# A change to a kernel

A Trainium2 kernel in Tile. Each change is traced through the code before it is run; then its result is given, and at the end why.

## The inputs

From the reference program:

~~~python
D_MODEL = 1024
BATCH = 1
SEQ = 256
DEPTH = 1
GRID_W = 64
CTX_LEN = 256
N_HEADS_M = 4
HEAD_DIM_M = 128
W_M = N_HEADS_M * HEAD_DIM_M
N_HEADS_H = 4
HEAD_DIM_H = 128
W_H = N_HEADS_H * HEAD_DIM_H
CONV_K = 3
CHUNK_M = 64
CHUNK_H = 32
N_EXPERTS = 32
TOP_K = 4
D_EXPERT = D_MODEL
SWIGLU_LIMIT = 7.0
SWIGLU_ALPHA = 1.702
MOE_BLOCK = 256
EPS = 1e-6
SPLIT_SIZES = (2 * W_M, W_M, W_M, W_H, W_H, W_H, 2 * W_H, D_MODEL, D_MODEL, 4 * N_HEADS_M)
SPLIT_POINTS = tuple(np.cumsum(SPLIT_SIZES)[:-1].tolist())
N_IN = int(sum(SPLIT_SIZES))
kernel_name = 'hybrid_mlstm_hgrn2_moe_dit'
_drawn_inputs = setup_inputs
def setup_inputs(seed: int = 0) -> dict:
    key = jax.random.key(seed)
    ks = jax.random.split(key, 32)
    nrm = jax.random.normal
    D, F, E, H = D_MODEL, D_EXPERT, N_EXPERTS, N_HEADS_M
    i_bias = 0.1 * nrm(ks[10], (DEPTH, 2, H))
    f_bias = 3.0 + 3.0 * jax.random.uniform(ks[11], (DEPTH, 2, H))
    b_in = jnp.concatenate([0.02 * nrm(ks[12], (DEPTH, N_IN - 4 * H)),
                            jnp.concatenate([i_bias, f_bias], axis=1).reshape(DEPTH, 4 * H)], axis=-1)
    return {
        'x': nrm(ks[0], (BATCH, SEQ, D)),
        'c': nrm(ks[1], (BATCH, D)),
        'ctx': nrm(ks[2], (BATCH, CTX_LEN, D)),
        'c_ctx': nrm(ks[3], (D,)),
        'w_ada': 0.5 * D ** -0.5 * nrm(ks[4], (DEPTH, D, 6 * D)),
        'b_ada': 0.02 * nrm(ks[5], (DEPTH, 6 * D)),
        'norm_mix_pre': 1.0 + 0.05 * nrm(ks[6], (DEPTH, D)),
        'norm_mix_post': 1.0 + 0.05 * nrm(ks[7], (DEPTH, D)),
        'norm_ffn_pre': 1.0 + 0.05 * nrm(ks[8], (DEPTH, D)),
        'norm_ffn_post': 1.0 + 0.05 * nrm(ks[9], (DEPTH, D)),
        'w_in': D ** -0.5 * nrm(ks[13], (DEPTH, D, N_IN)),
        'b_in': b_in,
        'conv_w': (CONV_K * CONV_K) ** -0.5 * nrm(ks[14], (DEPTH, CONV_K, CONV_K, 2 * W_M)),
        'lb_raw': 0.1 * nrm(ks[15], (DEPTH + 1, 2, W_H)),
        'm_norm': 1.0 + 0.05 * nrm(ks[16], (DEPTH, W_M)),
        'h_norm': 1.0 + 0.05 * nrm(ks[17], (DEPTH, W_H)),
        'w_pa': W_M ** -0.5 * nrm(ks[18], (DEPTH, W_M, D)),
        'w_pb': W_H ** -0.5 * nrm(ks[19], (DEPTH, W_H, D)),
        'w_out': D ** -0.5 * nrm(ks[20], (DEPTH, D, D)),
        'w_router': D ** -0.5 * nrm(ks[21], (DEPTH, D, E)),
        'b_router': 0.01 * nrm(ks[22], (DEPTH, E)),
        'w_gu': D ** -0.5 * nrm(ks[23], (DEPTH, E, D, 2 * F)),
        'b_gu': 0.02 * nrm(ks[24], (DEPTH, E, 2 * F)),
        'w_dn': F ** -0.5 * nrm(ks[25], (DEPTH, E, F, D)),
        'b_dn': 0.02 * nrm(ks[26], (DEPTH, E, D)),
    }
def setup_inputs(seed=0):
    import zlib
    import numpy as np
    out = dict(_drawn_inputs(seed))
    spreads = {}
    factors = {'norm_ffn_post': 3.786, 'lb_raw': 8.0, 'b_router': 4.083, 'b_gu': 8.0, 'b_dn': 8.0}
    for name, (base, spread) in spreads.items():
        noise = np.random.default_rng([zlib.crc32(name.encode()), seed]).standard_normal(out[name].shape)
        drawn = base * np.exp(spread * noise) if base else spread * noise
        out[name] = __import__('jax').numpy.asarray(drawn.astype(out[name].dtype))
    for name, factor in factors.items():
        out[name] = (out[name] * factor).astype(out[name].dtype)
    return out
~~~

## The kernel

This version passes the check below. Parts that the changes do not touch are left out, as marked.

~~~python
from contextlib import ExitStack
import concourse.bass as bass
import concourse.tile as tile
from concourse import mybir
from concourse._compat import with_exitstack
F32 = mybir.dt.float32
F32R = mybir.dt.float32r
BF = mybir.dt.bfloat16
I32 = mybir.dt.int32
U32 = mybir.dt.uint32
AF = mybir.ActivationFunctionType
OP = mybir.AluOpType
AX = mybir.AxisListType
PSUM = bass.MemoryType.PSUM
P = 128
D = 1024
KB = 8
T = 256
NTOK = 512
# ... lines 20 to 27 left out
MQ, MK, MV, MO = 0, 512, 1024, 1536
HQ, HI, HG, HF = 2048, 2560, 3072, 3584
# ... lines 30 to 54 left out
def layer_kernel(ctx: ExitStack, tc, x, c, ctxt, c_ctx, w_ada, b_ada, n_mix_pre, n_mix_post, n_ffn_pre,
                 n_ffn_post, w_in, b_in, conv_w, lb_raw, m_norm, h_norm, w_pa, w_pb, w_out, w_router,
# ... lines 57 to 59 left out
    w_ada, b_ada, w_in, b_in, conv_w = w_ada[0], b_ada[0], w_in[0], b_in[0], conv_w[0]
# ... lines 61 to 65 left out
    def pool(name, space=None, stack=ctx):
        kw = {} if space is None else {"space": space}
        return stack.enter_context(tc.tile_pool(name=name, bufs=1, reuse_waits="tile", **kw))
# ... lines 69 to 72 left out
    ident = cp.tile([P, P], F32, name="ident")
# ... lines 74 to 85 left out
    nwt = [cp.tile([P, w], F32, name=f"nwt{i}") for i, w in enumerate((1,) * 12 + (16,) * 2 + (2,) * 4)]
# ... lines 87 to 90 left out
    B_ADA, N_PRE, B_IN, N_FFN = 0, 48, 56, 108
    CONV, LB, MN, HN = 0, 72, 88, 92
    g2n = keep.tile([P, D], F32, name="g2n")
    xr = keep.tile([P, 4 * D], F32, name="xr")
    x1, h2 = (xr[:, i * 2 * D:(i + 1) * 2 * D].rearrange("p (c d) -> p c d", c=2) for i in range(2))
    hmh = keep.tile([P, 4 * 512], F32, name="hmh")
    h_m, h_h = (hmh[:, i * D:(i + 1) * D].rearrange("p (c f) -> p c f", c=2) for i in range(2))
# ... lines 98 to 100 left out
    psm = pst.enter_context(tc.tile_pool(name="psm", bufs=1, space=PSUM, side="right", reuse_waits="tile"))
# ... lines 102 to 109 left out
    cols = fs.tile([P, 116], F32, name="cols")
    cols2 = fs.tile([P, 96], F32, name="cols2")
    xl = fx.tile([P, KB, NTOK], F32R, name="xl")
    xh = fxh.tile([P, KB, NTOK], F32R, name="xh", tag="c8")
    fps = ExitStack()
    fp = pool("fp", stack=fps)
    qT = fp.tile([P, HM, T], F32, name="qT")
    kT = fp.tile([P, HM, NTOK], F32, name="kT")
    img = [fp.tile([P, 6, 66], F32, name=f"img{i}") for i in range(2)]
    cim = fp.tile([P, 258], F32, name="cim")
    msk = fp.tile([P, NCONST - C_CM], F32, name="msk")
    cmask = msk[:, 0:256].rearrange("p (d t) -> p d t", d=2)
    lmask = msk[:, 256:].rearrange("p (n t) -> p n t", t=32)
    mgb = fp.tile([P, 2], F32, name="mgb")
    wmg = fp.tile([P, KB, 16], F32, name="wmg")
    bvi = fp.tile([P, 2, 512], F32, name="bvi")
    shc = fp.tile([P, 2, KB], F32, name="shc")
    scc = fp.tile([P, 2, KB], F32, name="scc")
    lb = fp.tile([P, 8], F32, name="lb")
    olb = fp.tile([P, 8], F32, name="olb")
    nb = fp.tile([P, 8], F32, name="nb")
# ... lines 131 to 136 stand in the diff
    sp = pool("sp", stack=st)
    rows = sp.tile([P, P], F32, name="rows")
    rowc = bgu[0:16, 0:P]
# ... lines 140 to 155 stand in the diff
    nc.gpsimd.dma_start(rows[108:116], n_ffn_pre[0].rearrange("(a b) -> a b", b=P))
    nc.gpsimd.dma_start(rows2[0:72], conv_w.rearrange("i j (a b) -> (i j a) b", b=P))
    nc.gpsimd.dma_start(rows2[72:88], lb_raw.rearrange("l d (a b) -> (l d a) b", b=P))
    nc.gpsimd.dma_start(rows2[88:92], m_norm[0].rearrange("(a b) -> a b", b=P))
    nc.gpsimd.dma_start(rows2[92:96], h_norm[0].rearrange("(a b) -> a b", b=P))
    for t_ in (mgb, ada_sb, cs):
        nc.vector.memset(t_, 0.0)
    for i in range(2):
        nc.gpsimd.memset(img[i], 0.0)
    nc.gpsimd.memset(cim, 0.0)
    def ada_load(c0, k):
        w = raw_tile()
        nc.sync.dma_start(w, w_ada[k * P:(k + 1) * P, c0:c0 + 2048])
        return w
    def ada_mm(bank, w, k):
        for j in range(4):
            nc.tensor.matmul(bank[32 * j:32 * j + 32, :], cs[:, k, :], w[:, 512 * j:512 * j + 512],
                             start=(k == 0), stop=(k == KB - 1), skip_group_check=True)
    def mm_bank():
        return pmm.tile([P, 512], F32, name="mm", tag="mm", bufs=3)
    def half(w_, k0, nk, c0, n):
        def load():
            w = raw_tile()
            nc.sync.dma_start(w.rearrange("p (k f) -> p k f", f=n),
                              w_[k0 * P:(k0 + nk) * P, c0:c0 + n].rearrange("(k p) f -> p k f", p=P))
            return w
        return load
    n_split = [0]
    def split_tiles():
        n_split[0] += 1
        return [(ring0, ring1)[n_split[0] % 2].tile([P, 2048], F32R, name="wp", tag=t) for t in ("wh", "wl")]
    def split(w, eng):
        hi, lo = split_tiles()
        nc.scalar.copy(hi, w)
        eng.tensor_tensor(lo, w, hi.bitcast(F32), op=OP.subtract)
        return hi, lo
    def mm3(o, ls, rs, late):
        n = len(ls)
        for i, (a, b) in enumerate(((0, 0), (0, 1), (1, 0)) if late == 0 else ((0, 0), (1, 0), (0, 1))):
            for k in range(n):
                nc.tensor.matmul(o, ls[k][a], rs[k][b], start=(i + k == 0), stop=(i == 2 and k == n - 1))
    tc_ = psm.tile([P, 16], F32, name="tc_", tag="tr", bufs=1)
    nc.tensor.transpose(tc_, rowc, ident[0:16, 0:16])
    nc.vector.tensor_copy(csig[:, 1], tc_)
    nc.scalar.activation(csig[:, 0], csig[:, 1], AF.Sigmoid)
    nc.vector.tensor_mul(cs[:, :, 0:2], csig[:, 1].rearrange("p (r k) -> p k r", k=KB),
                         csig[:, 0].rearrange("p (r k) -> p k r", k=KB))
    def columns():
        tcol = psm.tile([P, 116], F32, name="tcol", tag="tr", bufs=1)
        nc.tensor.transpose(tcol, rows[0:116], ident[0:116, 0:116])
        nc.vector.tensor_copy(cols, tcol)
        nc.vector.tensor_scalar(nb, cols[:, B_IN + HF // P:B_IN + HF // P + 8], -1.0, None, op0=OP.mult)
    def bounds():
        tcol2 = psm.tile([P, 96], F32, name="tcol2", tag="O", bufs=1)
        nc.tensor.transpose(tcol2, rows2[0:96], ident[0:96, 0:96])
        nc.vector.tensor_copy(cols2, tcol2)
        nc.vector.tensor_sub(lb, cols2[:, LB:LB + 8], cols2[:, LB + 8:LB + 16])
        nc.scalar.activation(olb, lb, AF.Sigmoid, scale=-1.0)
        nc.scalar.activation(lb, lb, AF.Sigmoid)
    def rstd_begin(dst, src, n):
        w = dst.shape[-1]
        a, t = (nwt.pop()[:, 0:w] for _ in range(2))
        nc.vector.tensor_scalar(a, src, -0.5 / n, -0.5 * EPS, op0=OP.mult, op1=OP.add)
        nc.scalar.activation(dst, src, AF.Ln, bias=eps, scale=1.0 / n)
        ex = nc.scalar.activation(dst, dst, AF.Exp, scale=-0.5)
        def finish():
            nc.vector.tensor_mul(t, dst, dst)
            nc.vector.tensor_mul(t, t, a)
            nc.vector.scalar_tensor_tensor(dst, t, 1.5, dst, op0=OP.add, op1=OP.mult)
            return ex
        return finish
    def rstd_of(dst, src, n):
        return rstd_begin(dst, src, n)()
    tps = []
# ... lines 230 to 238 left out
    def normalised(toks, r, junk):
        sl = ss[:, 2 * r:2 * r + 2]
        sq = [nc.scalar.activation(junk, toks[:, i], AF.Square, accum_out=sl[:, i:i + 1]) for i in range(2)]
        with exp_table(sq):
            ex = rstd_of(sl, sl, D)
        for i in range(2):
            nc.vector.tensor_scalar(toks[:, i], toks[:, i], sl[:, i:i + 1], None, op0=OP.mult)
        return ex
    def tokens_T(toks):
        for i in range(2):
            for g in range(2):
                tp = psm.tile([P, 4, P], F32, name="tp", tag="A", bufs=2)
                for k in range(4):
                    tps.append(nc.tensor.transpose(tp[:, k], toks[:, i, (4 * g + k) * P:(4 * g + k + 1) * P], ident))
                dst = xs[:, 4 * g:4 * g + 4, i * P:(i + 1) * P]
                if g == 0:
# ... lines 255 to 285 stand in the diff
    hexp = []
    estack = []
    def step(n=1):
        for _ in range(n):
            while work:
                try:
                    next(work[0])
                    break
                except StopIteration:
                    work.pop(0)
    def blocks_T(n, *evac, late=0):
        def run(hi, lo):
            h3, l3 = (a.rearrange("p (k f) -> p k f", k=KB) for a in (hi, lo))
            for j, ev in enumerate(evac):
                def blk(j=j, ev=ev):
                    b = mm_bank()
                    cs_ = slice(j * P, (j + 1) * P)
                    mm3(b[:, 0:n], [(h3[:, k, cs_], l3[:, k, cs_]) for k in range(KB)],
                        [(xh[:, k, 0:n], xl[:, k, 0:n]) for k in range(KB)], late)
                    ev(b)
                yield blk
        return run
    def blocks_N(ev):
        def run(hi, lo):
            h3, l3 = (a.rearrange("p (k f) -> p k f", k=KB) for a in (hi, lo))
            for i in range(2):
                def blk(i=i):
                    b = mm_bank()
                    for c2 in range(2):
                        ts_ = slice((2 * i + c2) * P, (2 * i + c2 + 1) * P)
                        mm3(b[:, c2 * 256:(c2 + 1) * 256], [(xh[:, k, ts_], xl[:, k, ts_]) for k in range(KB)],
# ... lines 317 to 330 left out
    hq_ = hg2.enter_context(tc.tile_pool(name="hq_", bufs=1, side="right", reuse_waits="tile"))
# ... lines 332 to 343 left out
    def ev_hq(j):
        def ev(b):
            sg = hq_.tile([P, T], F32, name="sg", tag="sg", bufs=2)
            with after([cex]):
                sig.append(nc.scalar.activation(sg, b[:, 0:T], AF.Sigmoid, bias=bi(HQ + j * P)))
            nc.vector.scalar_tensor_tensor(hqT[:, j], b[:, 0:T], bi(HQ + j * P), sg, op0=OP.add, op1=OP.mult)
        return ev
    def ev_hf(r):
        def ev(b):
            if r % 4 < 2:
                sig.append(nc.scalar.activation(lf[r], b, AF.Sigmoid, bias=bi(HF + r * P)))
                sig.append(nc.scalar.activation(kk[r], b, AF.Sigmoid, bias=nb[:, r:r + 1], scale=-1.0))
# ... lines 356 to 358 left out
    def ev_hi(cc):
        def ev(b, i):
            nc.vector.tensor_add(hi_sb[:, 2 * i:2 * i + 2, cc * 256:(cc + 1) * 256], b.rearrange("p (c f) -> p c f", c=2),
                                 bvi[:, 1:2, cc * 256:(cc + 1) * 256].to_broadcast([P, 2, 256]))
# ... lines 363 to 366 left out
    def last_heads():
        sg2 = []
        with after(hexp):
            for r in (2, 6, 3, 7):
                sg2.append(nc.scalar.activation(kk[r], lf[r], AF.Sigmoid, scale=-1.0))
                sg2.append(nc.scalar.activation(lf[r], lf[r], AF.Sigmoid))
        estack.append(exp_table(sg2))
# ... lines 374 to 376 left out
    def hgrn_head(h):
        q = hqT[:, h]
        rl = (h, 4 + h)
        A = hq_.tile([P, 2, T], F32, name="A", tag="A_", bufs=1)
        nc.vector.tensor_tensor_scan(A[:, 0], scm[0], lf[rl[0]][:, 0:T], 0.0, OP.mult, OP.add)
        nc.vector.tensor_tensor_scan(A[:, 1, ::-1], scm[1][:, ::-1], lf[rl[1]][:, 0:T][:, ::-1], 0.0, OP.mult, OP.add)
# ... lines 383 to 386 left out
        nc.vector.tensor_tensor_scan(G[:, 0, 0:T - 1][:, ::-1], one, lf[rl[0]][:, T + 1:NTOK][:, ::-1], 0.0, OP.mult, OP.add)
        nc.vector.tensor_tensor_scan(G[:, 1, 1:T], one, lf[rl[1]][:, T:NTOK - 1], 0.0, OP.mult, OP.add)
        hexp.append(nc.scalar.activation(G, G, AF.Exp))
        for d in range(2):
            nc.gpsimd.tensor_tensor(G[:, d], G[:, d], kk[rl[d]][:, T:NTOK], op=OP.mult)
        X = xr[:, 0:14 * T].rearrange("p (d l t) -> p d l t", d=2, t=T)
        Y = hq_.tile([P, 2, 4, P], F32, name="Y", tag="Y", bufs=1)
        q2 = q.rearrange("p (c t) -> p c t", c=2)
        ks = hq_.tile([P, T], F32, name="ks", tag="ks", bufs=1)
        nc.gpsimd.tensor_tensor(ks, kk[rl[0]][:, 0:T], kk[rl[1]][:, 0:T], op=OP.add)
        yield
        for d in range(2):
            qh, kh = (1, 0) if d == 0 else (0, 1)
            for li, B in enumerate(LEVELS):
                a4 = A[:, d].rearrange("p (n u b) -> p n u b", u=2, b=B)
                x4 = X[:, d, li].rearrange("p (n u b) -> p n u b", u=2, b=B)
                n = T // (2 * B)
                ref = a4[:, :, 0, B - 1:B] if d == 0 else a4[:, :, 1, 0:1]
                ref = ref.to_broadcast([P, n, B])
                nc.vector.tensor_sub(x4[:, :, qh], a4[:, :, qh], ref)
                nc.vector.tensor_sub(x4[:, :, kh], ref, a4[:, :, kh])
            hexp.append(nc.scalar.activation(X[:, d], X[:, d], AF.Exp))
# ... lines 409 to 411 left out
            hexp.append(nc.scalar.activation(Y[:, d, 0:2], A[:, d].rearrange("p (c t) -> p c t", c=2), AF.Exp))
            hexp.append(nc.scalar.activation(Y[:, d, 2], A[:, d, last * P:(last + 1) * P], AF.Exp, bias=end))
            hexp.append(nc.scalar.activation(Y[:, d, 3], A[:, d, first * P:(first + 1) * P], AF.Exp, scale=-1.0, bias=end))
# ... lines 415 to 418 left out
        for d in range(2):
            qh, kh = (1, 0) if d == 0 else (0, 1)
            kc = kk[rl[d]][:, 0:T]
            for li, B in enumerate(LEVELS):
                x4 = X[:, d, li].rearrange("p (n u b) -> p n u b", u=2, b=B)
# ... lines 424 to 428 left out
        tr = psm.tile([P, 2, 2, P], F32, name="trh", tag="tr", bufs=1)
        for d in range(2):
            for ch in range(2):
                nc.tensor.transpose(tr[:, d, ch], G[:, d, ch * P:(ch + 1) * P], ident)
        kt = hq_.tile([P, 2, 2, P], F32, name="kt", tag="kt", bufs=1)
        nc.scalar.activation(kt, tr, AF.Identity)
        hs = slice(h * P, (h + 1) * P)
        yield
        so = psm.tile([P, 2, P], F32, name="so", tag="O", bufs=1)
# ... lines 438 to 444 left out
        for ch in range(2):
            blk = pts[:, 3 * ch]
            xl_ = lambda d, li, a, n: X[:, d, li, ch * P + a:ch * P + a + n]
# ... lines 448 to 457 left out
        for ch in range(2):
            db = psm.tile([P, NTERM, 32], F32, name="db", tag="A", bufs=2)
            for tm in range(NTERM):
                for j in range(4):
                    a = ch * P + 32 * j
                    if tm < NTERM - 1:
                        l_ = r_ = X[:, tm % 2, 2 + tm // 2, a:a + 32]
                    else:
                        l_, r_ = ks[:, a:a + 32], q[:, a:a + 32]
# ... lines 467 to 470 left out
            nc.vector.tensor_reduce(ds_, dm.rearrange("p n t -> p t n"), AX.X, OP.add)
            for j in range(4):
                sl = slice(32 * j, 32 * j + 32)
                nc.vector.tensor_copy(pt[sl, 3 * ch, sl], ds_[sl])
        yield
        for ch in range(2):
            o = psm.tile([P, P], F32, name="ho_", tag="O", bufs=1)
# ... lines 478 to 482 left out
    def ev_conv(blk, with_ctx):
        wcol = lambda t: cols2[:, CONV + 8 * t + blk:CONV + 8 * t + blk + 1]
        def ev(b):
            im = img[blk % 2]
            nc.scalar.activation(im[:, 1:5, 1:65], b[:, 0:T].rearrange("p (r w) -> p r w", w=64), AF.Identity,
                                 bias=bi(blk * P))
            y = kT[:, blk - 4] if with_ctx else qT[:, blk]
            y3 = y[:, 0:T].rearrange("p (r w) -> p r w", w=64)
            for t in range(9):
                src = im[:, t // 3:t // 3 + 4, t % 3:t % 3 + 64]
                if t == 0:
                    nc.vector.tensor_scalar(y3, src, wcol(t), None, op0=OP.mult)
                else:
                    nc.vector.scalar_tensor_tensor(y3, src, wcol(t), y3, op0=OP.mult, op1=OP.add)
            if with_ctx:
                nc.scalar.activation(cim[:, 1:257], b[:, T:NTOK], AF.Identity, bias=bi(blk * P))
                for t in range(3):
                    src = cim[:, t:t + T]
                    if t == 0:
                        nc.vector.tensor_scalar(y[:, T:NTOK], src, wcol(3 + t), None, op0=OP.mult)
                    else:
                        nc.vector.scalar_tensor_tensor(y[:, T:NTOK], src, wcol(3 + t), y[:, T:NTOK], op0=OP.mult,
                                                       op1=OP.add)
        return ev
    R36 = 36
    M = {}
    def mlstm_pool():
# ... lines 510 to 512 left out
        M["one"] = one1[0:R36].to_broadcast([R36, NTOK])
        for n in ("gi", "gf", "ga", "gb"):
            M[n] = mp.tile([R36, NTOK], F32, name=n + "_", tag=n + "_")
        M["gcol"] = mp.tile([P, 8, R36], F32, name="gcol")
    def gates():
# ... lines 518 to 520 left out
        b = mm_bank()
# ... lines 522 to 530 left out
        mm3(b, [(wz[:, k], wzl[:, k]) for k in range(KB)], [(xh[:, k], xl[:, k]) for k in range(KB)], 0)
        swap = lambda a: a.rearrange("p (h t) -> p h t", h=2)[:, ::-1, :]
        halves = lambda a: a.rearrange("p (h t) -> p h t", h=2)
        for dst, base, col in ((gi, 0, 0), (gf, 64, 1)):
            nc.scalar.activation(halves(dst[0:4]), swap(b[base:base + 4, :]), AF.Identity)
            nc.scalar.activation(dst[32:36], b[base + 32:base + 36, :], AF.Identity)
            nc.vector.tensor_scalar(dst, dst, mgb[0:R36, col:col + 1], None, op0=OP.add)
# ... lines 538 to 541 left out
        nc.vector.scalar_tensor_tensor(gf, gf, 0.0, ga_, op0=OP.min, op1=OP.subtract)
        nc.vector.tensor_tensor_scan(gb_[0:4], cone[0:4], gf[0:4], 0.0, OP.mult, OP.add)
        nc.vector.tensor_tensor_scan(gb_[32:36, ::-1], cone[32:36], gf[32:36, ::-1], 0.0, OP.mult, OP.add)
# ... lines 545 to 548 left out
        nc.vector.scalar_tensor_tensor(gb_, gb_, -1.0, ga_, op0=OP.mult, op1=OP.subtract)
        nc.vector.tensor_scalar(ga_, ga_, -1.0, None, op0=OP.mult)
        yield
        tg = psm.tile([P, 8, R36], F32, name="tg", tag="tr", bufs=1)
        for i, src in enumerate((gi, gb_)):
            for ch in range(4):
                nc.tensor.transpose(tg[:, 4 * i + ch], src[:, ch * P:(ch + 1) * P], ident[0:R36, 0:R36])
        nc.scalar.activation(gcol[:, 0:4], tg[:, 0:4], AF.Identity)
        nc.scalar.activation(gcol[:, 4:8], tg[:, 4:8], AF.Exp)
    def silu_qk():
        sg = hq_.tile([P, 2, NTOK], F32, name="csg", tag="Y")
        n_ = 0
        for h in range(HM):
            for a, n, sc in ((qT[:, h], T, float(P) ** -0.5), (kT[:, h], NTOK, None)):
                g = sg[:, n_ % 2, 0:n]
                n_ += 1
                sig.append(nc.scalar.activation(g, a, AF.Sigmoid))
# ... lines 566 to 569 left out
    def ev_v(cc):
        def ev(b, i):
            bv = bvi[:, 0:1, cc * 256:(cc + 1) * 256].rearrange("p o (h d) -> p o h d", d=P)
            for c2 in range(2):
                nc.vector.tensor_add(v_sb[:, 2 * i + c2, 2 * cc:2 * cc + 2, 0:P],
# ... lines 575 to 582 left out
    def mlstm_head(h):
        mp, ga_ = M["mp"], M["ga"]
        sA = psm.tile([P, 2, T], F32, name="sA", tag="A", bufs=2)
        sB = psm.tile([P, 2, T], F32, name="sB", tag="A", bufs=2)
# ... lines 587 to 590 left out
        mb = psm.tile([P, 2, T], F32, name="mb", tag="tr", bufs=1)
        for d in range(2):
            lat = slice(T, NTOK) if d == 0 else slice(0, T)
            r = 32 * d + h
            nc.tensor.matmul(mb[:, d], ident[0:R36, r:r + 1].to_broadcast([R36, P]), ga_[:, lat], start=True, stop=True)
# ... lines 596 to 598 left out
        for d in range(2):
            nc.vector.tensor_tensor(nx[:, d, 0:3:2], nm[:, d].rearrange("p (c t) -> p c t", c=2),
                                    cmask[:, d:d + 1].to_broadcast([P, 2, P]), op=OP.add)
            nc.vector.tensor_copy(nx[:, d, 1], nm[:, d, (1 - d) * P:(2 - d) * P])
        yield
        W = []
        for d in range(2):
            wt = mp.tile([P, 7, P], F32, name="wt", tag=f"wt{d}", bufs=1)
            for ch in range(2):
                exps.append(nc.scalar.activation(wt[:, 2 * ch:2 * ch + 2], nm[:, d].rearrange("p (c t) -> p c t", c=2),
                                                 AF.Exp, bias=g_col(d, 0, True, ch, h)))
            lo, hi = ((4, 6), (6, 7)) if d == 0 else ((4, 5), (5, 7))
            for ch, (a, z) in enumerate((lo, hi)):
                exps.append(nc.scalar.activation(wt[:, a:z], nx[:, d, a - 4:z - 4], AF.Exp, bias=g_col(d, 0, False, ch, h)))
# ... lines 613 to 620 left out
            W.append(wt)
        yield
        for tch in range(2):
            o = psm.tile([P, 2, P + 1], F32, name="mo_", tag="O", bufs=1)
            for d in range(2):
# ... lines 626 to 631 left out
                for n, (blk, vch) in enumerate(terms):
# ... lines 633 to 642 left out
            nc.vector.scalar_tensor_tensor(dst, o[:, 1, 0:P], dn2[:, 1:2], dst, op0=OP.mult, op1=OP.add)
# ... lines 644 to 646 left out
    def late_pool():
        hg2.close()
        L["stack"] = ExitStack()
        lp = L["pool"] = L["stack"].enter_context(tc.tile_pool(name="late", bufs=1, side="right", reuse_waits="tile"))
# ... lines 651 to 653 left out
        L["ga"], L["gb"] = (xr[:, i * 2 * D:(i + 1) * 2 * D].rearrange("p (k t) -> p k t", t=T) for i in range(2))
        L["g1n"] = lp.tile([P, D], F32, name="g1n")
        L["hj"] = ada_sb[:, 0]
    def ada_rest():
# ... lines 658 to 660 left out
        for hf in range(2):
            b = mm_bank()
            for k in range(KB):
                ada_mm(b, ada_load(2048 + 2048 * hf, k), k)
                step(1)
            nc.vector.tensor_add(ada_sb[:, hf], ada_sb[:, hf], b)
    def router_columns():
        t = psm.tile([P, 4, P], F32, name="s2t", tag="tr", bufs=1)
        ji = lambda a: a.rearrange("p (j i) -> p j i", j=2)
        for hf, rows_, dst in ((0, slice(64, 128, 32), s2c), (1, slice(0, 64, 32), a2c)):
            for i in range(4):
                nc.tensor.transpose(t[:, i], ada_sb[:, hf, i * P:(i + 1) * P], ident)
            nc.vector.tensor_copy(ji(dst), t[:, :, rows_].rearrange("p i j -> p j i"))
        nc.vector.scalar_tensor_tensor(a2c, a2c, 1.0, cols[:, N_FFN:N_FFN + KB], op0=OP.add, op1=OP.mult)
        b = psm.tile([P, E], F32, name="sbp", tag="tr", bufs=1)
        for k in range(KB):
            nc.tensor.matmul(b, s2c[:, k:k + 1].to_broadcast([P, P]), wr_sb[:, k], start=(k == 0), stop=(k == KB - 1))
        nc.vector.tensor_add(br_sb, br_sb, b)
        nc.vector.tensor_tensor(wr_sb, wr_sb, a2c[:, :, None].to_broadcast([P, KB, E]), op=OP.mult)
    def ada_rows():
        router_columns()
        dr = tc.dram_tile([8, 512], F32, name="dr")
        for hf in range(2):
            nc.sync.dma_start(dr[4 * hf:4 * hf + 4, :], ada_sb[0:P:32, hf])
        for i, dst, vec in ((0, L["g1n"], n_mix_post[0]), (3, g2n, n_ffn_post[0])):
            nc.sync.dma_start(dst, bass.AP(tensor=dr.tensor, offset=dr.offset + 1024 * i, ap=[[0, P], [1, D]]))
            nrm = M["mp"].tile([P, D], F32, name="nrm", tag="wt1")
            nc.sync.dma_start(nrm, bcast_rows(vec, D))
            nc.vector.tensor_mul(dst, dst, nrm)
    def ev_gate(n, c0, blk):
        def ev(b):
            nc.scalar.activation(L[n][:, blk], b[:, 0:T], AF.Identity, bias=bi(c0 + blk * P))
        return ev
# ... lines 694 to 705 stand in the diff
    mv_ = [(win(MV + 256 * cc), blocks_N(ev_v(cc))) for cc in range(2)]
    def to_hgrn():
        silu_qk()
        estack.append(exp_table(sig))
        for r in (0, 4, 1, 5):
            log_f(r)
    def first_heads():
        work.extend(hgrn_head(h) for h in (0, 1))
    def to_last():
        step(100)
        last_heads()
    def to_mlstm():
        step(100)
# ... lines 719 to 727 stand in the diff
    unit(*hf_[2])
    unit(*hf_[3], None, ada_rest)
    unit(*mv_[0], to_last)
    unit(*mv_[1])
    def to_late():
        to_mlstm()
        step(100)
        work.extend(mlstm_head(h) for h in range(HM))
        late_pool()
        ada_rows()
    def head_norms():
        step(100)
        gmo, ghg, gga = (L[n] for n in ("mo", "hg", "ga"))
        hss, hj = yss, L["hj"]
# ... lines 742 to 749 left out
        with after(exps[-8:] + [ex]):
            sg3.append(nc.scalar.activation(gmo, gmo, AF.Sigmoid))
            for j in range(HM):
                sg = hj[:, (j % 2) * T:(j % 2) * T + T]
                sg3.append(nc.scalar.activation(sg, ghg[:, j], AF.Sigmoid))
                nc.gpsimd.tensor_tensor(ghg[:, j], ghg[:, j], sg, op=OP.mult)
            for j in range(2):
                sg3.append(nc.scalar.activation(gga[:, 4 * j:4 * j + 4], gga[:, 4 * j:4 * j + 4], AF.Sigmoid))
        for i, (src, gate, nrm) in enumerate(((h_m, gmo, MN), (h_h, ghg, HN))):
            for h in range(HM):
                tr = psm.tile([P, 2, P], F32, name="tra", tag="A", bufs=2)
                for ch in range(2):
                    sl = src[:, ch, h * P:(h + 1) * P]
                    nc.vector.tensor_scalar(sl, sl, hss[:, 8 * i + 4 * ch + h:8 * i + 4 * ch + h + 1], None, op0=OP.mult)
                    nc.tensor.transpose(tr[:, ch], sl, ident)
                nc.vector.scalar_tensor_tensor(gate[:, h], tr.rearrange("p c t -> p (c t)"),
                                               cols2[:, nrm + h:nrm + h + 1], gate[:, h], op0=OP.mult, op1=OP.mult)
                hi, lo = L["aT"][:, 0, i], L["aT"][:, 1, i]
                nc.scalar.copy(hi[:, h], gate[:, h])
# ... lines 769 to 771 left out
    for c0, n, cnt_ in ((HG, "hg", 2), (MO, "mo", 2), (GA, "ga", 4), (GB, "gb", 4)):
        for cc in range(cnt_):
            unit(win(c0 + 256 * cc), blocks_T(T, ev_gate(n, c0, 2 * cc), ev_gate(n, c0, 2 * cc + 1)),
                 to_late if first else head_norms if (n, cc) == ("gb", 2) else None)
# ... lines 776 to 780 left out
    ctmp = xr[:, 0:3 * D].rearrange("p (c d) -> p c d", c=3)
    nc.sync.dma_start(ctmp[:, 0:2], ctxt.rearrange("(t p) d -> p t d", p=P))
    cex = normalised(ctmp[:, 0:2], 1, ctmp[:, 2])
    def small_loads():
        nc.sync.dma_start(msk, consts[:, C_CM:NCONST])
        nc.sync.dma_start(bvi[:, 0], bcast_rows(b_in[MV:MV + 512], 512))
        nc.sync.dma_start(bvi[:, 1], bcast_rows(b_in[HI:HI + 512], 512))
        nc.sync.dma_start(wmg, w_in[:, MG:MG + 16].rearrange("(k p) f -> p k f", p=P))
        for g, (col, pp) in enumerate(((0, 0), (0, 32), (1, 0), (1, 32))):
            nc.sync.dma_start(mgb[pp:pp + 4, col:col + 1],
                              b_in[MG + 4 * g:MG + 4 * g + 4].rearrange("(a b) -> a b", b=1))
        tmp = hq_.tile([P, 352], F32, name="tmp", tag="Y")
        nc.sync.dma_start(tmp, consts[:, 0:352])
        nc.vector.tensor_copy(tri, tmp[:, C_TRI:C_TRI + P])
        nc.vector.tensor_copy(idb, tmp[:, C_ID:C_ID + P])
        nc.vector.tensor_copy(iot, tmp[:, C_IOT:C_IOT + CAP])
        nc.vector.tensor_copy(ecol, tmp[:, C_ROW:C_ROW + E])
# ... lines 798 to 803 stand in the diff
        with after([cex] if i == 0 else []):
            nxt = prep(units[i + 1]) if i + 1 < len(units) else None
        for blk in u[1](*cur):
            blk()
            step(2 if work and len(work) <= 2 else 1)
        if u[3]:
            u[3]()
        if i == 0:
            with after(sig[-1:] + tps[-1:]):
                bounds()
        if i == 2:
            small_loads()
        cur = nxt
    step(100)
    show("h_m", hmh[:, 0:D])
    show("h_h", hmh[:, D:2 * D])
# ... lines 820 to 828 left out
    hb0, hb2 = (rl.tile([P, 2, D], BF, name=n) for n in ("hb0", "hb2"))
# ... lines 830 to 849 left out
    merges = [half(w_pa, 0, HM, 0, 512), half(w_pb, 0, HM, 0, 512), half(w_pa, 0, HM, 512, 512),
              half(w_pb, 0, HM, 512, 512)]
    mraw = [merges[0]()]
    gu_first = [load_gu(0, i) for i in range(2)]
    mraw.append(merges[1]())
    t, load_c2 = load_gu(0, 2, False)
    gu_first.append(t)
    load_c2(0)
    wout = [half(w_out, 0, KB, 256 * i, 256) for i in range(4)]
# ... lines 859 to 863 left out
    yh, yl = (xl.rearrange("p k t -> p (k t)")[:, i * 2 * D:(i + 1) * 2 * D].rearrange("p (k t) -> p k t", t=T)
              for i in range(2))
    wo = [None] * 4
    def split_out(q_, hl_, eng, w):
        nc.scalar.copy(hl_[0], w)
        eng.tensor_tensor(hl_[1], w, hl_[0].bitcast(F32), op=OP.subtract)
        wo[q_] = [a.rearrange("p (k f) -> p k f", k=KB) for a in hl_]
# ... lines 871 to 873 left out
    gu_first.append(t)
    def parts_of(blks):
        for blk in blks:
            nc.scalar.copy(yh[:, blk], gga[:, blk])
        for blk in blks:
            low_part(blk)
    for n_ in range(4):
# ... lines 881 to 883 left out
        else:
            split_out(0, split_tiles(), nc.vector, w0)
# ... lines 886 to 902 left out
        blks = [slice(4 * q_ + 2 * j2, 4 * q_ + 2 * j2 + 2) for j2 in range(2)]
        for j2, blk in enumerate(blks):
            b = mm_bank()
            for j in range(2):
                cs_ = slice((2 * j2 + j) * P, (2 * j2 + j + 1) * P)
                mm3(b[:, j * T:(j + 1) * T], [(wh_[:, k, cs_], wl_[:, k, cs_]) for k in range(HM)],
# ... lines 909 to 914 left out
    split_out(1, split_tiles(), nc.vector, w1)
# ... lines 916 to 918 left out
    split_out(3, split_tiles(), nc.gpsimd, hmh)
    halves_ = [slice(512 * hf, 512 * hf + 512) for hf in range(2)]
# ... lines 921 to 925 left out
    toks_ = [slice(ch * P, (ch + 1) * P) for ch in range(2)]
    banks_ = {}
    def terms(ch, q_, part, ks):
        b = banks_.setdefault((ch, q_ // 2), None)
        if b is None:
            b = banks_[ch, q_ // 2] = mm_bank()
        l, r = ((0, 0), (1, 0), (0, 1))[part]
        for k in ks:
            nc.tensor.matmul(b[:, (q_ % 2) * 256:(q_ % 2) * 256 + 256], (yh, yl)[l][:, k, toks_[ch]], wo[q_][r][:, k],
                             start=(part == 0 and k == 0), stop=(part == 2 and k == KB - 1), skip_group_check=True)
# ... lines 936 to 941 left out
    def first_norm(ch):
        r1 = yss[:, ch:ch + 1]
        nc.vector.tensor_add(r1, ys2[:, ch, 0:1], ys2[:, ch, 1:2])
        return rstd_begin(r1, r1, D)
    def residual(ch, hf):
        hs_, r1 = halves_[hf], yss[:, ch:ch + 1]
        nc.vector.scalar_tensor_tensor(x1[:, ch, hs_], ybuf[:, ch, hs_], r1, x1[:, ch, hs_], op0=OP.mult, op1=OP.add)
    def second_norm(ch):
        r2 = yss[:, 2 + ch:3 + ch]
        nc.vector.tensor_add(r2, xs2[:, ch, 0:1], xs2[:, ch, 1:2])
        return rstd_begin(r2, r2, D)
# ... lines 953 to 994 left out
    def turned(ch, g):
        tr = psm.tile([P, 4, P], F32, name="trr", tag="A", bufs=2)
        for k in range(4):
            nc.tensor.transpose(tr[:, k], x1[:, ch, (4 * g + k) * P:(4 * g + k + 1) * P], ident)
        return tr
    def logits(ch):
        lT = psm.tile([P, P], F32, name="lT", tag="O", bufs=1)
        for g in range(2):
            for k in range(4):
                nc.tensor.matmul(lT[32 * k:32 * k + 32], wr_sb[:, 4 * g + k], xT[ch][g][:, k], start=(g == 0),
                                 stop=(g == 1), skip_group_check=True)
        return lT
    def logits_back(ch, lT):
        l_sb = trT[:, ch * P:(ch + 1) * P]
        nc.scalar.copy(l_sb, lT)
        lgs[ch] = psm.tile([P, 4, E], F32, name="lgs", tag="tr", bufs=1)
        nc.tensor.transpose(lgs[ch].rearrange("p k e -> p (k e)"), l_sb, ident)
    def select(ch):
        nc.vector.tensor_reduce(lsum[:, ch], lgs[ch].rearrange("p k e -> p e k"), AX.X, OP.add)
        nc.vector.scalar_tensor_tensor(lg[:, ch], lsum[:, ch], yss[:, 2 + ch:3 + ch], br_sb, op0=OP.mult, op1=OP.add)
# ... lines 1015 to 1017 left out
        nc.vector.tensor_tensor(eq[:, ch], ecol[:, None, :].to_broadcast([P, 4, E]),
                                idf[:, ch, 0:4, None].to_broadcast([P, 4, E]), op=OP.is_equal)
        with nc.allow_low_precision("sums of at most one 1"):
            nc.vector.tensor_reduce(mbf[:, ch], eq[:, ch].rearrange("p j e -> p e j"), AX.X, OP.add)
    def biases(e, n=CAP):
        G = P // n
        W = D // G
        banks = [p_.tile([P, 512], F32, name=t, tag=t, bufs=1 + (t == "sc"))[:, 0:W]
                 for p_, t in (((pb, "pg"), (pb, "pu")) if n == CAP else ((pb, "dn"), (pm, "sc")))]
        for u in range(2):
            for g in range(G):
                j, c0 = divmod(D * u + W * g, 512)
                nc.tensor.matmul(banks[u][n * g:n * g + n, :], ident[:, 4 * e + j:4 * e + j + 1].to_broadcast([P, n]),
                                 bgu[:, c0:c0 + W], start=True, stop=False, skip_group_check=True)
        return banks
    def token_slots(ch):
        nc.vector.tensor_scalar(big[:, ch], mbf[:, ch], -BIG, BIG, op0=OP.mult, op1=OP.add)
        nc.vector.tensor_add(R[:, ch], rk[:, ch], big[:, ch])
        nc.vector.tensor_scalar(oh0[:, ch], iot, R[:, ch, 0:1], None, op0=OP.is_equal)
    def part(i, ch, hf, eng=nc.scalar):
        d, h, x_, r2 = hb[i][:, ch, halves_[hf]], h2[:, ch, halves_[hf]], x1[:, ch, halves_[hf]], yss[:, 2 + ch:3 + ch]
        if i == 2:
            eng.tensor_tensor(d, h, hb1[:, ch, halves_[hf]], op=OP.subtract)
        elif i == 1:
            nc.scalar.copy(d, h)
        else:
            nc.scalar.activation(d, x_, AF.Identity, scale=r2)
    def rest(ch, hf, eng):
        h, x_, r2, h0 = h2[:, ch, halves_[hf]], x1[:, ch, halves_[hf]], yss[:, 2 + ch:3 + ch], hb0[:, ch, halves_[hf]]
        if eng is nc.vector:
            eng.scalar_tensor_tensor(h, x_, r2, h0, op0=OP.mult, op1=OP.subtract)
        else:
            eng.tensor_scalar(h, x_, r2, None, op0=OP.mult)
            eng.tensor_tensor(h, h, h0, op=OP.subtract)
    def first_tokens(ch):
        for i in range(3):
            for k in range(KB):
                nc.tensor.matmul(xp[:, k], hb[i][:, ch, k * P:(k + 1) * P], oh0[:, ch],
                                 start=(ch == 0 and i == 0 and k == 0), stop=(ch == 1 and i == 2), skip_group_check=True)
# ... lines 1057 to 1064 left out
    nc.scalar.copy(xT[0][0], t00)
    nc.scalar.copy(xT[0][1], t01)
# ... lines 1067 to 1079 left out
    nc.scalar.copy(xT[1][1], t11)
# ... lines 1081 to 1086 left out
    rk = psm.tile([P, 3, E], F32, name="rk", tag="O", bufs=1)
# ... lines 1088 to 1128 left out
    nc.vector.tensor_scalar(big[:, 0, 0:4], big[:, 0, 0:4], float(CAP), None, op0=OP.add)
    nc.vector.tensor_reduce(cmax, big[:, 0], AX.X, OP.max)
# ... lines 1131 to 1133 left out
    nc.vector.tensor_reduce(tsm, tw, AX.X, OP.add)
# ... lines 1135 to 1137 left out
    nc.vector.tensor_tensor(eq, eq, tw[:, :, :, None].to_broadcast(shape), op=OP.mult)
    nc.vector.tensor_reduce(wsel, eq.rearrange("p c j e -> p c e j"), AX.X, OP.add)
# ... lines 1140 to 1147 left out
    spread = nc.gpsimd.tensor_copy(wT4, wsel.unsqueeze(2).to_broadcast([P, 2, 4, E]))
    def sum_bias():
        wtp = pm.tile([P, T], F32, name="wtp", tag="sc", bufs=2)
        for ch in range(2):
            nc.tensor.transpose(wtp[:, ch * P:(ch + 1) * P], wT4[:, ch].rearrange("p j e -> p (j e)"), ident)
        nc.vector.tensor_copy(wT, wtp)
        for q_ in range(4):
            b = pm.tile([P, 2, 256], F32, name="b", tag="sc", bufs=2)
            ps_ = slice(32 * q_, 32 * q_ + 32)
# ... lines 1157 to 1160 left out
    def load_gus(e):
        gu = gu_first if e == 0 else []
        while len(gu) < 4:
            gu.append(load_gu(e, len(gu)))
# ... lines 1165 to 1192 left out
    def gate_up(e, banks, gu, xg, n=CAP, between=()):
        G = P // n
        W = D // G
        for k in range(KB):
            if k in between:
                between[k]()
            for u in range(2):
                for g in range(G):
                    c0 = D * u + W * g
                    nc.tensor.matmul(banks[u][n * g:n * g + n, :], xg[:, k], gu[k // 2][:, k % 2, c0:c0 + W],
                                     start=False, stop=(k == KB - 1), skip_group_check=True)
# ... lines 1204 to 1207 left out
        nc.vector.scalar_tensor_tensor(u, u, 1.0, g, op0=OP.add, op1=OP.mult)
        nc.vector.tensor_mul(u, u, s)
        return u
    def act_T(u, n=CAP):
# ... lines 1212 to 1214 left out
        for j in range(J):
            nc.tensor.transpose(tp[:, j].rearrange("p g c -> p (g c)"), u[:, j * P:(j + 1) * P], ident)
# ... lines 1217 to 1220 left out
    def down_mm(dn, aT_, hf, n=CAP):
# ... lines 1222 to 1224 left out
        for j in range(J):
            for g in range(G):
                i = J * g + j
                nc.tensor.matmul(b[n * g:n * g + n, :], aT_[:, j, g], dn[i // 4][:, i % 4, hf * 512:hf * 512 + 512],
                                 start=(j == 0), stop=(j == J - 1), skip_group_check=True)
        nc.scalar.copy(ys[0], b)
        nc.vector.tensor_sub(ys[1], b, ys[0].bitcast(F32))
    def scatter(e, ohT, hf, first=False):
        for ch in range(2):
# ... lines 1234 to 1239 left out
            else:
                nc.vector.scalar_tensor_tensor(dst, s, wsel[:, ch, e:e + 1], dst, op0=OP.mult, op1=OP.add)
    def more_slots(e, gu, dn, first):
        nc.vector.tensor_scalar(R[:, :, e], R[:, :, e], -float(first), None, op0=OP.add)
# ... lines 1244 to 1248 left out
    def down_last(e, dn, aT_, ohT):
        b = pb.tile([P, 512], F32, name="dn", tag="dn")
        for g in range(2):
            for j in range(4):
                for hf in range(2):
                    nc.tensor.matmul(b[64 * hf:64 * hf + 64, :], aT_[:, j, g], dn[g][:, j, hf * 512:hf * 512 + 512],
                                     start=(g == 0 and j == 0), stop=(g == 1 and j == 3), skip_group_check=True)
        estack.append(exp_table([nc.scalar.copy(ys[0], b)]))
        nc.vector.tensor_sub(ys[1], b, ys[0].bitcast(F32))
        for ch in range(2):
            for hf in range(2):
                ps_ = slice(64 * hf, 64 * hf + 64)
# ... lines 1261 to 1264 left out
                nc.vector.scalar_tensor_tensor(dst, s, wsel[:, ch, e:e + 1], dst, op0=OP.mult, op1=OP.add)
# ... lines 1266 to 1275 left out
    for e in range(E):
# ... lines 1277 to 1279 left out
        if prev:
            pe, pdn, pu, paT, pohT = prev
            k = 1 if 1 < e <= NE else 4
            def first_half():
                if pe < NE:
                    paT.append(act_T(pu))
# ... lines 1286 to 1311 left out
    order = [i for n, i in enumerate(order) if n not in ((6 * E - 1) % NR, (6 * E - 2) % NR)]
# ... lines 1313 to 1320 left out
    e, dn, _, aT_, ohT = prev
    down_last(e, dn, aT_[0], ohT)
    for ch in range(2):
        r = yss[:, 4 + ch:5 + ch]
        nc.vector.tensor_add(r, yss[:, 2 * ch:2 * ch + 1], yss[:, 2 * ch + 1:2 * ch + 2])
        rstd_of(r, r, D)
        for hf in range(2):
            hs_ = slice(512 * hf, 512 * hf + 512)
# ... lines 1329 to 1333 left out
_INS = ["x", "c", "ctx", "c_ctx", "w_ada", "b_ada", "norm_mix_pre", "norm_mix_post", "norm_ffn_pre", "norm_ffn_post",
        "w_in", "b_in", "conv_w", "lb_raw", "m_norm", "h_norm", "w_pa", "w_pb", "w_out", "w_router", "b_router",
        "w_gu", "b_gu", "w_dn", "b_dn"]
_OUTS = [((1, 256, 1024), "float32")]
def kernel(**inputs):
# ... lines 1339 to 1345 left out
    for name in _INS + ["consts"]:
        a = _constants() if name == "consts" else _np.ascontiguousarray(inputs[name])
        arrays[f"in_{name}_dram"] = a
        args.append(nc.dram_tensor(f"in_{name}_dram", a.shape, _mybir.dt.from_np(a.dtype), kind="ExternalInput").ap())
    for i, (shape, dtype) in enumerate(_OUTS):
        dt = _mybir.dt.from_np(_np.dtype(dtype))
        args.append(nc.dram_tensor(f"out_{i}_dram", shape, dt, kind="ExternalOutput").ap())
# ... lines 1353 to 1356 left out
~~~

## The check

Each version is built for the chip and then run in the instruction-level simulator with its race detector on. The run must end, and the outputs must be finite and agree with the reference within bounds. A version can fail by a data race, a semaphore race, a deadlock, NaN or inf, wrong values, a read of memory that it has not written, or a refusal by the build. The simulator fills memory that was never written with NaN and refuses most reads of bytes that still belong to an earlier tile. Tile gives a tile its slot at its first write; tiles of one tag take their slots in the order in which the code first writes them, while other ready work may be reordered; a deadlock over slots is found when the kernel is built.

## Change 1, to the kernel above

~~~diff
--- before.py
+++ after.py
@@ -131,6 +131,7 @@
     ss = fp.tile([P, 4], F32, name="ss")
     cs = fp.tile([P, KB, 32], F32, name="cs")
     csig = fp.tile([P, 2, 16], F32, name="csig")
+    msum = fp.tile([P, 4, 2], F32, name="msum")
     def raw_tile():
         return ringr.tile([P, 2048], F32, name="w", tag="w", bufs=2)
     st = ExitStack()
@@ -140,16 +141,17 @@
     rows2 = sp.tile([P, P], F32, name="rows2")
     x_sb = x1
     mrow = bgu
-    ada_w = [sp.tile([P, 2048], F32, name=f"aw{k}") for k in range(KB)]
-    def ada_first(k):
-        nc.sync.dma_start(ada_w[k], w_ada[k * P:(k + 1) * P, 0:2048])
+    def ada_cols(i):
+        t = sp.tile([P, KB, 512], F32, name="aw", tag="aw", bufs=2)
+        for h in range(2):
+            nc.sync.dma_start(t[:, :, 256 * h:256 * h + 256], w_ada[:, D * h + 256 * i:D * h + 256 * i + 256]
+                              .rearrange("(k p) f -> p k f", p=P))
+        return t
     nc.sync.dma_start(ident, consts[:, C_ID:C_ID + P])
-    ada_first(0)
-    nc.scalar.dma_start(rowc[0:8], c[0].rearrange("(a b) -> a b", b=P))
-    nc.scalar.dma_start(rowc[8:16], c_ctx.rearrange("(a b) -> a b", b=P))
+    nc.sync.dma_start(rowc[0:8], c[0].rearrange("(a b) -> a b", b=P))
+    nc.sync.dma_start(rowc[8:16], c_ctx.rearrange("(a b) -> a b", b=P))
+    ada_w = [ada_cols(0)]
     nc.sync.dma_start(x_sb, x.rearrange("(t p) d -> p t d", p=P))
-    for k in range(1, KB):
-        ada_first(k)
     nc.gpsimd.dma_start(rows[0:48], b_ada.rearrange("(a b) -> a b", b=P))
     nc.gpsimd.dma_start(rows[48:56], n_mix_pre[0].rearrange("(a b) -> a b", b=P))
     nc.gpsimd.dma_start(rows[56:108], b_in[0:6656].rearrange("(a b) -> a b", b=P))
@@ -255,31 +257,55 @@
                     nc.vector.tensor_copy(dst, tp)
                 else:
                     nc.scalar.copy(dst, tp)
-    def modulate(r):
-        for k in range(KB):
+    def modulate(r, ks=range(KB)):
+        for k in ks:
             sl = slice(r * T, (r + 1) * T)
             nc.vector.tensor_scalar(xh[:, k, sl], xs[:, k], scc[:, r, k:k + 1], shc[:, r, k:k + 1], op0=OP.mult,
                                     op1=OP.add)
             nc.scalar.activation(xs[:, k], xs[:, k], AF.Identity, scale=scc[:, r, k:k + 1], bias=shc[:, r, k:k + 1])
             nc.vector.tensor_sub(xl[:, k, sl], xs[:, k], xh[:, k, sl].bitcast(F32))
+    def win(c0):
+        return half(w_in, 0, KB, c0, 256)
+    NF = 3
+    fw = []
+    for i, c0 in enumerate((HQ, HQ + 256, MQ)):
+        w = win(c0)()
+        ada_w.append(ada_cols(i + 1))
+        hl_ = split_tiles() if i < 2 else [sp.tile([P, 2048], F32R, name=n) for n in ("w2h", "w2l")]
+        nc.scalar.copy(hl_[0], w)
+        nc.vector.tensor_tensor(hl_[1], w, hl_[0].bitcast(F32), op=OP.subtract)
+        fw.append([a.rearrange("p (k f) -> p k f", k=KB) for a in hl_])
     normalised(x_sb, 0, h2[:, 0])
     tokens_T(x_sb)
     with after(tps[-1:]):
         columns()
-    bank = mm_bank()
-    for k in range(KB):
-        ada_mm(bank, ada_w[k], k)
-    nc.vector.tensor_copy(mrow, bank)
-    mt = psm.tile([P, 4, P], F32, name="mt", tag="tr", bufs=1)
-    for s in range(4):
-        tps.append(nc.tensor.transpose(mt[:, s], mrow[:, s * P:(s + 1) * P], ident))
-    mv_ = mt.rearrange("p s (j r) -> p j s r", r=32)
-    sc4 = lambda a: a.rearrange("p (j s) -> p j s", s=4)
-    for r in range(2):
-        nc.vector.tensor_add(sc4(scc[:, r]), mv_[:, 2:4, :, r], sc4(cols[:, B_ADA + 8:B_ADA + 16]))
-        nc.vector.scalar_tensor_tensor(scc[:, r], scc[:, r], 1.0, cols[:, N_PRE:N_PRE + 8], op0=OP.add, op1=OP.mult)
-        nc.vector.tensor_add(sc4(shc[:, r]), mv_[:, 0:2, :, r], sc4(cols[:, B_ADA:B_ADA + 8]))
-    modulate(0)
+    fb = [mm_bank() for _ in range(NF)]
+    for i in range(4):
+        bank = psm.tile([P, 512], F32, name="ada", tag="O", bufs=1)
+        for s in range(2):
+            for j in range(4):
+                nc.tensor.matmul(bank[32 * j:32 * j + 32, :], cs[:, 2 * j + s, :], ada_w[i][:, 2 * j + s],
+                                 start=(s == 0), stop=(s == 1), skip_group_check=True)
+        nc.vector.tensor_copy(mrow, bank)
+        mt = psm.tile([P, 4, P], F32, name="mt", tag="tr", bufs=1)
+        for s in range(4):
+            tps.append(nc.tensor.transpose(mt[:, s], mrow[:, s * P:(s + 1) * P], ident))
+        nc.vector.tensor_reduce(msum, mt.rearrange("p s (j r) -> p s r j", r=32)[:, :, 0:2], AX.X, OP.add)
+        two = slice(2 * i, 2 * i + 2)
+        col = lambda c0: cols[:, c0 + 2 * i:c0 + 2 * i + 2][:, None, :].to_broadcast([P, 2, 2])
+        rs_ = lambda h: msum[:, 2 * h:2 * h + 2].rearrange("p s r -> p r s")
+        nc.vector.tensor_add(shc[:, :, two], rs_(0), col(B_ADA))
+        nc.vector.tensor_add(scc[:, :, two], rs_(1), col(B_ADA + 8))
+        nc.vector.scalar_tensor_tensor(scc[:, :, two], scc[:, :, two], 1.0, col(N_PRE), op0=OP.add, op1=OP.mult)
+        ks = (2 * i, 2 * i + 1)
+        modulate(0, ks)
+        for u in range(NF):
+            for k in ks:
+                for j in range(2):
+                    cs_ = slice(j * P, (j + 1) * P)
+                    for n, (a, b) in enumerate(((0, 0), (0, 1), (1, 0))):
+                        nc.tensor.matmul(fb[u][:, j * T:(j + 1) * T], fw[u][a][:, k, cs_], (xh, xl)[b][:, k, 0:T],
+                                         start=(k + j + n == 0), stop=(k == KB - 1 and n == 2), skip_group_check=True)
     bi = lambda col: cols[:, B_IN + col // P:B_IN + col // P + 1]
     work = []
     sig = []
@@ -694,12 +720,10 @@
     units = []
     def unit(load, run, before=None, after_=None):
         units.append((load, run, before, after_))
-    def win(c0):
-        return half(w_in, 0, KB, c0, 256)
     def ctx_tokens():
         tokens_T(ctmp[:, 0:2])
         modulate(1)
-    mq_ = [(win(MQ + 256 * cc), blocks_T(T, ev_conv(2 * cc, False), ev_conv(1 + 2 * cc, False))) for cc in range(2)]
+    mq_ = [None if cc == 0 else (win(MQ + 256 * cc), blocks_T(T, ev_conv(2 * cc, False), ev_conv(1 + 2 * cc, False))) for cc in range(2)]
     mk_ = [(win(MK + 256 * cc), blocks_T(NTOK, ev_conv(4 + 2 * cc, True), ev_conv(5 + 2 * cc, True))) for cc in range(2)]
     hf_ = [(win(HF + 128 * r), blocks_T(NTOK, ev_hf(r), ev_hf(r + 1))) for r in (0, 4, 2, 6)]
     hi_ = [(win(HI + 256 * cc), blocks_N(ev_hi(cc))) for cc in range(2)]
@@ -719,9 +743,7 @@
         mlstm_pool()
         work.append(gates())
         step(2)
-    for cc in range(2):
-        unit(win(HQ + 256 * cc), blocks_T(T, ev_hq(2 * cc), ev_hq(2 * cc + 1), late=1 - cc), None, cc and ctx_tokens)
-    for u in (mq_[0], hf_[0], mq_[1], mk_[0], hf_[1], mk_[1]):
+    for u in (mq_[1], hf_[0], mk_[0], hf_[1], mk_[1]):
         unit(*u)
     unit(*hi_[0], to_hgrn)
     unit(*hi_[1], None, first_heads)
@@ -798,6 +820,10 @@
         nc.sync.dma_start(wr_sb, w_router.rearrange("(k p) e -> p k e", p=P))
         nc.sync.dma_start(br_sb, bcast_rows(b_router, E))
         nc.sync.dma_start(bgu, b_gu.rearrange("e (j f) -> (e j) f", f=512))
+    first_ev = [ev_hq(j) for j in range(4)] + [ev_conv(0, False), ev_conv(1, False)]
+    for i in (4, 5, 0, 1, 2, 3):
+        first_ev[i](fb[i // 2][:, (i % 2) * T:(i % 2 + 1) * T])
+    ctx_tokens()
     for i, u in enumerate(units):
         if u[2]:
             u[2]()
~~~

### Trace

**Step 1. The hunks in order.**
- Hunk 1 adds `msum`, [P,4,2], in pool `fp`.
- Hunk 2 replaces eight `aw{k}` tiles with tag `aw`, bufs=2, each [P,8,512]. It moves the `rowc` loads to the sync queue and puts `ada_cols(0)` before `x_sb`.
- Hunk 3 gives `modulate` a `ks` argument and moves `win` up. It splits three weight windows (HQ, HQ+256, MQ) early into `fw`. It computes the modulation in four parts through PSUM tags "O" and "tr", and interleaves three projection banks `fb` (tag "mm").
- Hunk 4 removes the old `win` and sets `mq_[0]` to None.
- Hunk 5 drops the two HQ units and `mq_[0]` from `units`, and with them the `ctx_tokens` hook.
- Hunk 6 evacuates `fb` through `first_ev` and calls `ctx_tokens()`, both before the unit loop.

**Step 2. Does `ada_cols` place the right columns?** For i=0 the halves hold w_ada columns 0:256 and 1024:1280. For i=3 they hold 768:1024 and 1792:2048. Each DMA writes [P,8,256] from a source rearranged to (p,k,f), so the shapes agree. A tile is 8*512*4 = 16 KiB and two are 32 KiB. With `w2h` and `w2l` at 8 KiB each, the total is 48 KiB against the 64 KiB removed from `sp`. Space shrinks there, and `msum` costs 32 bytes.

**Step 3. Is the reduction over K complete?** Row group j takes `cs[:, 2*j+s]` with `ada_w[i][:, 2*j+s]` for s=0,1. Group 0 covers k=0,1 and group 3 covers k=6,7. The start flag is set at s=0 for each 32-partition quadrant. The Trainium skill's PSUM page limits a start to the bank and the quadrants written, so groups in different quadrants do not clear one another. After the transposes, `mt[p,s,32j+r]` holds the partial for j. The view `p s r j` cut to r 0:2 is [P,4,2,4], and the reduction over j gives [P,4,2], which is the shape of `msum`. All four partials are added, so the sum closes.

**Step 4. Do the shift and scale columns match?** Slots s=0,1 are shift blocks 2i and 2i+1, while s=2,3 are the scale blocks. `rs_(0)` is (p,r,s) = [P,2,2], as is `shc[:, :, two]`. `col(B_ADA)` reads columns 2i and 2i+1, and `col(B_ADA + 8)` reads the scale bias. `col(N_PRE)` starts at column 48. Each add has only SBUF inputs, and the reduction has one PSUM input. `columns()` has written `cols` before this. The operands are legal.

**Step 5. Are the `fb` flags right with two halves in one bank?** At u=0, k=0, j=0, n=0 start is true and clears the bank's bits. At j=1, k=0, n=0 start is false and columns 256:512 have clear bits, so they are overwritten. For k=1 and k=7 every write accumulates. The last stop comes at k=7, n=2. Ada matmuls and transposes that run in between use other banks. The three products are hi·hi, hi·lo and lo·hi for each k, the same set as in `mm3`. The sum is sound.

**Step 6. Can the slots of PSUM deadlock?** `fb` uses all three "mm" buffers. Until `first_ev` reads them no other `mm_bank()` appears in the printed lines. "ada" in "O" is freed by the copy to `mrow`, and `mt` in "tr" by the reduction. `tcol` and `tc_` precede `mt` in "tr" and are both copied out. No held slot waits for itself.

**Step 7. Can the `aw` and `w` rings deadlock?** `ada_cols(2)` needs the slot of `ada_w[0]`, freed by the i=0 ada matmuls. In written order `nc.scalar.copy(hl_[0], w)` for MQ comes before `normalised`, whose result feeds the transposes written before those matmuls. Would strict written order close a cycle through the sync queue? The MQ load has another tag, `w`, whose slot is freed by the first split. It is ready while `ada_cols(2)` waits for its slot, and ready work may be reordered. The i=0 ada matmuls depend only on `cs`, `ada_w[0]` and the free "O" bank. The cycle therefore needs an order that the scheduler is not bound to take. It is a small residual risk, not a finding.

**Step 8. Do the split tiles live long enough?** `n_split` becomes 1 and then 2, so HQ sits in `ring1` and HQ+256 in `ring0`. MQ has its own tiles in `sp`. A later split takes a ring slot only after the `fb` matmuls that read it, all of which are written earlier. Where `st` closes is in left-out lines, so nothing rests on it.

**Step 9. What do the moved evacuations read?** The order is `for i in (4, 5, 0, 1, 2, 3)`. At the first trip, i=4, `first_ev[4]` is `ev_conv(0, False)` on `fb[2][:, 0:256]`. It writes `img[0]` from the bank with `bi(0)`, which reads `cols`, already written. Then at t=0 it issues `nc.vector.tensor_scalar(y3, src, wcol(t), None, op0=OP.mult)`. `wcol(0)` is `cols2[:, 0:1]`, since CONV=0 and blk=0. At t=8 it is `cols2[:, 64:65]`. Trip i=5 reads columns 1 to 65 in the same way.

**Step 10. Who writes `cols2` before that?** The printed writer is `nc.vector.tensor_copy(cols2, tcol2)` inside `bounds()`. The initial memsets cover `mgb`, `ada_sb`, `cs`, `img` and `cim`, not `cols2`. The DMA of `conv_w` goes to `rows2`, not to `cols2`. The printed call of `bounds()` is in the unit loop: `if i == 0:` and then `with after(sig[-1:] + tps[-1:]): bounds()`. Formerly `mq_[0]` was units[2], so its `ev_conv` came after that call. Now `first_ev` comes before the loop begins, and no hunk moves `bounds()`.

**Step 11. Could scheduling repair the order?** Tile derives dependencies from the order in which the code names the accesses. The read has no earlier write to depend on, and the later copy becomes a write after a read that must follow it. `cols2` also has no slot until its first write. Thus the 18 convolution instructions of blocks 0 and 1 read a tile that nothing has filled, on every schedule.

**Step 12. The rest.** `ev_hq(0..3)` uses `bi`, `cex` and `hqT`, none of which needs `cols2`. `ctx_tokens()` reads `ctmp` after `cex` and writes `xh` and `xl` columns 256:512 before any 512-wide unit. `mq_[0]` = None is no longer passed to `unit`. These close.

**Step 13. Forecast.** The certain fault is the read of `cols2` by `wcol` in `ev_conv(0, False)` before `bounds()` writes it. It outranks the possible slot cycle of step 7, which free reordering avoids. NaN in `qT` would only be its consequence. The expected first failure is a read of never-written memory.

Verdict before the run: it reads memory that it has not written, or goes out of bounds (chance of passing: 3 in 100).

### Result

The version read memory that it had not written, or went out of bounds.

~~~text
RuntimeError: Attempt to read data for sbuf tensor cols2_131 (id: 43) accessed memory that's uninitialized
~~~

## Trying a fix

Steps 9 and 10 found this fault: the tensor `cols2_131` in the message is the tile `cols2`, read through `wcol` from `first_ev` before `bounds()`. The call moves ahead of both convolutions; ordering it after `cex` replaces the still empty `sig[-1:]`.

~~~diff
--- before.py
+++ after.py
@@ -822,4 +822,6 @@
         nc.sync.dma_start(bgu, b_gu.rearrange("e (j f) -> (e j) f", f=512))
     first_ev = [ev_hq(j) for j in range(4)] + [ev_conv(0, False), ev_conv(1, False)]
+    with after([cex] + tps[-1:]):
+        bounds()
     for i in (4, 5, 0, 1, 2, 3):
         first_ev[i](fb[i // 2][:, (i % 2) * T:(i % 2 + 1) * T])
@@ -835,7 +837,4 @@
         if u[3]:
             u[3]()
-        if i == 0:
-            with after(sig[-1:] + tps[-1:]):
-                bounds()
         if i == 2:
             small_loads()
~~~

The copy into `cols2` now precedes all 18 convolution reads, and `bounds()` still runs once. Its `tcol2` takes the single "O" slot after the fourth `ada` bank has been copied out, so no slot cycle appears. No space is added. The remaining risk is a second fault behind this one, in the early use of the projection banks, the split rings or left-out pool lines. Chance of passing: 77 in 100.

The patched version passed the check.

The run confirms that naming `bounds()` before the evacuations ends the fault, and that no second one stood behind it in this check; the patched version was not run on a chip. It is a cure and keeps the whole change. The edge on `cex` is more order than `cols2` needs and was not tested alone; what `after` does is in left-out lines. Only the transpose and the copy had to move, so the `lb` and `olb` work could have stayed in the loop.

## Why change 1 failed

The rule comes from the code and the language: dependencies follow the order in which accesses are named, so a later write cannot feed an earlier read. In the kernel before the change `mq_[0]` was the third unit, so `bounds()` had been named two units earlier.

By the code a chip would be harmed too (not run): the weights would be whatever SBUF held, and heads 0 and 1 of `qT` would be convolved with them.

The trace in hindsight. The forecast was right. Step 10 decided it, by tracing `cols2` to its one printed writer; step 9 gave the first reads, and step 11 the count of 18, which recounts as 2 × 9. The result settles step 7's doubt: the program was built, so the `aw` ring made no deadlock, and the patched version keeps that ring unchanged. Step 6's slots passed as well, with `tcol2` named after the last "ada" bank in tag "O". Step 8 left the closing of `st` open, as its lines are left out. Step 11's remark about the missing slot was not needed: the build accepted the program, and the fault showed as a read of uninitialized memory.

To carry over. When a change moves a consumer closure such as an evacuation ahead of a loop, list every tile that the closure reads, helper lambdas included, and find for each the call that writes it. A setup call left inside the loop then comes too late.
